# A change to a kernel

A Trainium2 kernel in raw Bass. Each change is traced through the code before it is run; then its result is given, and at the end why.

## The inputs

From the reference program:

~~~python
D_MODEL = 1024
BATCH = 1
SEQ = 1024
DEPTH = 1
DSA_HEADS = D_MODEL // 128
DSA_HEAD_DIM = 64
DSA_LATENT = D_MODEL // 8
IDX_HEADS = 4
IDX_DIM = 32
TOPK_MAX = 256
DIFF_HEADS = D_MODEL // 256
DIFF_QK_DIM = 64
DIFF_V_DIM = 2 * DIFF_QK_DIM
DSA_OUT = DSA_HEADS * DSA_HEAD_DIM
DIFF_OUT = DIFF_HEADS * DIFF_V_DIM
MIX_WIDTH = DSA_OUT + DIFF_OUT
IN_SPLITS = (DSA_HEADS * DSA_HEAD_DIM,
             DSA_LATENT,
             IDX_HEADS * IDX_DIM,
             IDX_DIM,
             IDX_HEADS,
             DIFF_HEADS * 2 * DIFF_QK_DIM,
             DIFF_HEADS * 2 * DIFF_QK_DIM,
             DIFF_HEADS * DIFF_V_DIM)
IN_WIDTH = sum(IN_SPLITS)
Q_BLOCK = 128
N_GROUPS = 4
EXPERTS_PER_GROUP = 8
N_EXPERTS = N_GROUPS * EXPERTS_PER_GROUP
EXPERT_TOPK = 2
D_EXPERT = D_MODEL // 4
EPS = 1e-6
kernel_name = "hybrid_dsa_diffattn_hmoe_block"
_drawn_inputs = setup_inputs
def setup_inputs(seed: int = 0) -> dict:
    key = jax.random.key(seed)
    ks = jax.random.split(key, 26)
    f32 = jnp.float32
    D = D_MODEL
    def nrm(k, shape, std):
        return jax.random.normal(k, shape, f32) * std
    def gain(k, shape):
        return 1.0 + 0.05 * jax.random.normal(k, shape, f32)
    return {
        "x": nrm(ks[0], (BATCH, SEQ, D), 1.0),
        "c": nrm(ks[1], (BATCH, D), 1.0),
        "w_ada": nrm(ks[2], (DEPTH, D, 6 * D), 0.5 * D ** -0.5),
        "b_ada": nrm(ks[3], (DEPTH, 6 * D), 0.02),
        "g_attn": gain(ks[4], (DEPTH, D)),
        "w_in": nrm(ks[5], (DEPTH, D, IN_WIDTH), D ** -0.5),
        "g_kv": gain(ks[6], (DEPTH, DSA_LATENT)),
        "w_uk": nrm(ks[7], (DEPTH, DSA_HEADS, DSA_LATENT, DSA_HEAD_DIM), DSA_LATENT ** -0.5),
        "w_uv": nrm(ks[8], (DEPTH, DSA_HEADS, DSA_LATENT, DSA_HEAD_DIM), DSA_LATENT ** -0.5),
        "lam_q1": nrm(ks[9], (DEPTH, DIFF_QK_DIM), 0.1),
        "lam_k1": nrm(ks[10], (DEPTH, DIFF_QK_DIM), 0.1),
        "lam_q2": nrm(ks[11], (DEPTH, DIFF_QK_DIM), 0.1),
        "lam_k2": nrm(ks[12], (DEPTH, DIFF_QK_DIM), 0.1),
        "g_sub": gain(ks[13], (DEPTH, DIFF_V_DIM)),
        "w_out": nrm(ks[14], (DEPTH, MIX_WIDTH, D), MIX_WIDTH ** -0.5),
        "g_moe": gain(ks[15], (DEPTH, D)),
        "w_group": nrm(ks[16], (DEPTH, D, N_GROUPS), D ** -0.5),
        "b_group": nrm(ks[17], (DEPTH, N_GROUPS), 0.01),
        "w_router": nrm(ks[18], (DEPTH, D, N_EXPERTS), D ** -0.5),
        "b_router": nrm(ks[19], (DEPTH, N_EXPERTS), 0.01),
        "w_gate": nrm(ks[20], (DEPTH, N_EXPERTS, D, D_EXPERT), D ** -0.5),
        "w_up": nrm(ks[21], (DEPTH, N_EXPERTS, D, D_EXPERT), D ** -0.5),
        "w_down": nrm(ks[22], (DEPTH, N_EXPERTS, D_EXPERT, D), D_EXPERT ** -0.5),
        "g_final": gain(ks[23], (D,)),
    }
def setup_inputs(seed=0):
    import zlib
    import numpy as np
    out = dict(_drawn_inputs(seed))
    spreads = {}
    factors = {'g_kv': 7.386,
     'lam_q1': 8.0,
     'lam_k1': 8.0,
     'lam_k2': 43.744,
     'g_sub': 5.134,
     'g_moe': 3.457,
     'b_group': 8.0,
     'b_router': 8.0,
     'lam_q2': 8.0}
    for name, (base, spread) in spreads.items():
        noise = np.random.default_rng([zlib.crc32(name.encode()), seed]).standard_normal(out[name].shape)
        drawn = base * np.exp(spread * noise) if base else spread * noise
        out[name] = __import__('jax').numpy.asarray(drawn.astype(out[name].dtype))
    for name, factor in factors.items():
        out[name] = (out[name] * factor).astype(out[name].dtype)
    return out
~~~

## The kernel

This version passes the check below. Parts that the changes do not touch are left out, as marked.

~~~python
import math
from contextlib import ExitStack
import concourse.bass as bass
from concourse import mybir
F32 = mybir.dt.float32
I32 = mybir.dt.int32
U32 = mybir.dt.uint32
BF16 = mybir.dt.bfloat16
ALU = mybir.AluOpType
ACT = mybir.ActivationFunctionType
AX_X = mybir.AxisListType.X
P = 128
BANK = 512
# ... lines 14 to 37 left out
def hybrid_layer(nc, x, c, w_ada, b_ada, g_attn, w_in, g_kv, w_uk, w_uv, lam_q1, lam_k1, lam_q2, lam_k2,
                 g_sub, w_out, g_moe, w_group, b_group, w_router, b_router, w_gate, w_up, w_down, g_final, out):
    _, S, D = x.shape
    T = S // P
    KC = D // P
    _, NH, LAT, DH = w_uk.shape
# ... lines 44 to 46 left out
    NE = w_router.shape[2]
    EPG = NE // NG
    NR = NG + NE
# ... lines 50 to 56 left out
    NDIFF = DIFF // DV
    TOPK = min(256, S // 4)
    T0 = TOPK // P
    EPS = 1e-6
    LAM0 = 0.8 - 0.6 * math.exp(0.0)
    NEG = -1e30
# ... lines 63 to 69 stand in the diff
    NOV = 30
    SPILLED = 6
    EARLY = 4
    IN_X = 2
    CHUNKS = [a for a in SEQ for _ in range(CAPS[a])]
    NSTEP = len(CHUNKS) // 4
    NT = NSTEP + NOV
# ... lines 77 to 82 left out
    UNITS = 4
# ... lines 84 to 92 left out
    parts, last_use = [], {}
# ... lines 94 to 116 left out
    y_dram = nc.dram_tensor("expert_rows", [2 * S, D], F32, kind="Internal").ap()
    ctx = ExitStack()
    with ctx:
        def sb(name, shape, dt=F32):
            return ctx.enter_context(nc.sbuf_tensor(name, shape, dt))
        def sem(name):
            return ctx.enter_context(nc.semaphore(name))
# ... lines 124 to 136 left out
        HT = sb("HT", [P, KC, S])
        QKV = sb("QKV", [P, 6 * 4096])
        X = sb("X", [P, 8192])
        SC = sb("SC", [P, SCW])
        BIAS = sb("BIAS", [P, 3, S])
        W7 = sb("W7", [P, 4 * S])
        R = sb("R", [P, S])
        ident = sb("ident", [P, P])
        ones = sb("ones", [P, P])
        earlier = sb("earlier", [P, P])
# ... lines 147 to 160 left out
        cact32 = sb("cact32", [P, KC, 32])
# ... lines 162 to 165 left out
        ss = sb("ss", [P, 4 * T])
# ... lines 167 to 171 left out
        wgr = sb("wgr", [P, KC, NR])
# ... lines 173 to 182 left out
        logits = sb("logits", [P, T, NR])
# ... lines 184 to 190 left out
        ovi = sb("ovi", [P, NOV + 2], I32)
        PS = ctx.enter_context(nc.psum_tensor("PS", [P, 8, BANK], F32))
# ... lines 193 to 196 left out
        lst, dst_rows = (SC[:, 4 * S + NT * i:4 * S + NT * (i + 1)].bitcast(I32) for i in range(2))
# ... lines 198 to 205 left out
        XT = X[:, :].rearrange("p (t d) -> p t d", t=T)
# ... lines 207 to 217 left out
        HF = HT[:, :, :].rearrange("p k n -> p (k n)")
# ... lines 219 to 253 left out
        ranked, rank_ps, rank_read, runs = sem("ranked"), sem("rank_ps"), sem("rank_read"), sem("runs")
# ... lines 255 to 258 left out
        lam_ready, lam_exp, op_sb = sem("lam_ready"), sem("lam_exp"), sem("op_sb")
        cols_ps, cols_sb, cexp_done, cact_done = sem("cols_ps"), sem("cols_sb"), sem("cexp_done"), sem("cact_done")
        sq_done, rstd_done, xn_done = sem("sq_done"), sem("rstd_done"), sem("xn_done")
        rstd_lat, rstd_x2, rstd_out = 3, 3, 3 + T
# ... lines 263 to 274 left out
        dchain, sel_done = sem("dchain"), sem("sel_done")
# ... lines 276 to 280 left out
        act_in = sem("act_in")
# ... lines 282 to 287 left out
        oh_done, route_done = sem("oh_done"), sem("route_done")
        gu_in = [sem(f"gu_in{i}") for i in range(GUS)]
        dn_in = [sem(f"dn_in{i}") for i in range(DNS)]
        xg_in = [sem(f"xg_in{i}") for i in range(2)]
        y_out = [sem(f"y_out{i}") for i in range(2)]
# ... lines 293 to 299 stand in the diff
                 QKV[:, 12288:16384], SC[:, 0:4096]]
        dn_at = [QKV[:, 4096:6144], QKV[:, 10240:12288], QKV[:, 18432:20480], QKV[:, 16384:18432], X[:, 4096:6144],
                 X[:, 6144:8192], BIAS[:, 0:2, :].rearrange("p a n -> p (a n)")]
# ... lines 303 to 321 stand in the diff
        pairs = lat_v[:, 256:512]
        ovc = lat_v[:, 256:256 + 5 * NE].rearrange("p (a e) -> p a e", e=NE)
        chosen, tally = (BIAS[:, 0, T * NE * i:T * NE * (i + 1)].rearrange("p (t e) -> p t e", t=T) for i in range(2))
        em, fell, gk = BIAS[:, 0, 512:512 + NE], BIAS[:, 0, 544:544 + NE], BIAS[:, 0, 576:576 + NG]
        past_row, slot_row = BIAS[:, 0, 640:768], BIAS[:, 0, 768:896]
        iota_last, iota_128, iota_1 = gkv[:, :], gsub[:, 0:NOV + 1], gsub[:, 64:64 + NOV]
# ... lines 328 to 330 left out
        low_tok, high_tok = by_slot(R[:, 0:8 * NSTEP], NSTEP), by_slot(R[:, 160:160 + 16 * NSTEP], 2 * NSTEP)
# ... lines 332 to 337 left out
        weight_is = R[:, 160:160 + 24 * NSTEP].bitcast(BF16).rearrange("p (k t a n) -> p k t a n", k=2, t=T, a=3)
# ... lines 339 to 346 left out
        def gate_up_load(sp, e, b, halves=(0, 1)):
# ... lines 348 to 353 left out
        passed, tables_set = sem("passed"), sem("tables_set")
# ... lines 355 to 360 stand in the diff
            eng.sem_inc(passed, 1)
        block = ctx.enter_context(nc.Block())
        @block.sync
        def _(sp):
            sp.dma_start(vrows[0:MODC, :], b_ada[0, 0:2 * D].rearrange("(j p) -> j p", p=P)).then_inc(vec_in, 16)
            for i, v in enumerate((c, g_attn)):
# ... lines 367 to 379 left out
            def b_load(r):
                sp.dma_start(brow[:, r % 2, :], b_ada[:, BANK * (4 + r):BANK * (5 + r)]).then_inc(b_in[r % 2], 16)
# ... lines 382 to 408 left out
            for r in range(NROW):
# ... lines 410 to 413 left out
                sp.dma_start(mod_dram[:, BANK * r:BANK * (r + 1)], mrow[r % 4]).then_inc(row_out[r % 4], 16)
# ... lines 415 to 419 left out
            for i in range(4, HALVES // 2):
# ... lines 421 to 426 stand in the diff
                sp.wait_ge(row_out[i], 4 * NROW)
            for i, src in enumerate((mod_dram[0, D:2 * D], mod_dram[0, 2 * D:3 * D], g_moe[0])):
# ... lines 429 to 431 left out
            sp.dma_start(gate_row, mod_dram[:, 0:D].partition_broadcast(P).rearrange("p o n -> p (o n)")
                         ).then_inc(vec_in, 16)
            sp.wait_ge(pv_done, GROUPS[NA])
            for t in range(T):
                sp.dma_start(XT[:, t, :], x_d[t]).then_inc(x_in[min(t, 1)], 16)
# ... lines 437 to 444 left out
            for t in range(SPILLED):
# ... lines 446 to 449 left out
                elif t == EARLY + 1:
# ... lines 451 to 453 left out
                    sp.wait_ge(op_sb, 2 * EARLY)
# ... lines 455 to 470 left out
            sp.wait_ge(route_done, 1)
# ... lines 472 to 476 left out
            sp.wait_ge(sel_ps, 5)
# ... lines 478 to 483 stand in the diff
                    for w in freed(n, GUS):
                        gate_up_load(sp, expert_of(w), w % GUS)
                if n >= 1:
# ... lines 487 to 492 stand in the diff
                e = sp.value_load(ovi[0:1, bass.ds(j, 1)], min_val=0, max_val=NE - 1)
                gate_up_load(sp, e, b)
                down_load(sp, e, b)
            with sp.If(n_ov > 0):
# ... lines 497 to 500 left out
                with sp.Fori(0, NOV // 2) as i:
                    for b in range(2):
                        with sp.If(n_ov > 2 * i + b):
                            sp.wait_ge(y_sb, 4 * i + 2 * (NSTEP + b + 1))
# ... lines 505 to 518 stand in the diff
            link = Chain(pool, pchain)
            pool.memset(ident[:, :], 0.0).then_inc(pchain, 1)
            pool.memset(earlier[:, :], 1.0).then_inc(pchain, 1)
            link.n = 2
            pool.wait_ge(pchain, 2)
            pool.affine_select(out=ident[:, :], in_=ident[:, :], compare_op=ALU.not_equal, fill=1.0, base=0,
                               pattern=[[-1, P]], channel_multiplier=1).then_inc(consts, 1)
            pool.memset(ones[:, :], 1.0).then_inc(consts, 1)
            pool.affine_select(out=earlier[:, :], in_=earlier[:, :], compare_op=ALU.is_ge, fill=0.0, base=-1,
                               pattern=[[1, P]], channel_multiplier=-1).then_inc(consts, 1)
            pool.memset(neghalf[:, :], -0.5).then_inc(consts, 1)
            pool.memset(part32[:, :], 1.0 / 32).then_inc(consts, 1)
            for odd, step in enumerate((1, -1)):
                pool.iota(iota_p[:, :].rearrange("p (g q o s) -> p q g o s", g=2, q=2, o=8)[:, odd],
                          pattern=[[2 * ROWS, 2], [step, 8], [8, 4]], base=(ROWS + 7) * odd, channel_multiplier=0,
                          allow_small_or_imprecise_dtypes=True).then_inc(consts, 1)
            pool.iota(tok1[:, :], pattern=[[0, 1]], base=1, channel_multiplier=1,
                      allow_small_or_imprecise_dtypes=True).then_inc(consts, 1)
            pool.iota(first_tok[:, :], pattern=[[S, 2], [P, T]], base=0, channel_multiplier=0,
                      allow_small_or_imprecise_dtypes=True).then_inc(consts, 1)
            pool.iota(iota_t[:, :], pattern=[[1, NT]], base=0, channel_multiplier=0,
                      allow_small_or_imprecise_dtypes=True).then_inc(consts, 1)
            pool.iota(tok[:, :], pattern=[[P, T]], base=0, channel_multiplier=1,
                      allow_small_or_imprecise_dtypes=True).then_inc(consts, 1)
            link(pool.iota(R[:, :], pattern=[[1, S]], base=P - S, channel_multiplier=-1,
                           allow_small_or_imprecise_dtypes=True))
            pool.affine_select(out=R[:, :], in_=R[:, :], compare_op=ALU.is_ge, fill=NEG, base=S - P,
                               pattern=[[-1, S]], channel_multiplier=1).then_inc(consts, 1)
            def rstd(col, n, width, scale=1.0):
                link(pool.tensor_scalar(ss[:, col:col + n], ss[:, col:col + n], 1.0 / width, EPS, ALU.mult, ALU.add))
                return pool.tensor_tensor(ss[:, col:col + n], ss[:, col:col + n], neghalf[:, 0:n], ALU.pow)
            for half in range(2):
                pool.wait_ge(sq_done, T // 2 * (half + 1))
                rstd(T // 2 * half, T // 2, D).then_inc(rstd_done, 1)
            pool.wait_ge(w_in_out, 16)
            pool.tensor_copy(WD[:, :, 0:LAT], WI[:, :, 0:LAT]).then_inc(wcopy, 1)
            pool.tensor_copy(WD[:, :, LAT:LAT + IH], WI[:, :, NIDX - IH:NIDX]).then_inc(wcopy, 1)
# ... lines 556 to 561 stand in the diff
                pool.wait_ge(ix_acc, IH * (i + 1))
                diag = SC[:, sc_off[t] + P * t:sc_off[t] + P * (t + 1)]
                pool.affine_select(out=diag, in_=diag, compare_op=ALU.is_ge, fill=LOW, base=0,
                                   pattern=[[-1, P]], channel_multiplier=1).then_inc(ix_mask, 1)
# ... lines 566 to 586 left out
            for t in range(T):
                pool.wait_ge(x2_sq, t + 1)
                rstd(2 * T + t, 1, D).then_inc(rstd_done, 1)
            def gather(n):
                if n >= 2:
                    pool.wait_ge(t_ps, n - 1)
                if n >= HELD:
                    m = n - HELD
                    pool.wait_ge(y_out[m % 2], 16 * (m // 2 + 1))
                pool.indirect_dma_start(out=held[n % HELD], out_offset=None, in_=h2_dram,
                                        in_offset=bass.IndirectOffsetOnAxis(ap=lst[:, n:n + 1].bitcast(U32), axis=0),
                                        bounds_check=S - 1, oob_is_err=False).then_inc(xg_in[n % 2], 16)
            def scatter(n):
# ... lines 600 to 606 stand in the diff
                pool.tensor_copy(idx[:, b:b + 1], lst[:, bass.ds(n, 1)]).then_inc(idx_done, 1)
                pool.tensor_copy(idx[:, b + 2:b + 3], dst_rows[:, bass.ds(n, 1)]).then_inc(idx_done, 1)
# ... lines 609 to 612 left out
                pool.indirect_dma_start(out=held[ob], out_offset=None, in_=h2_dram,
                                        in_offset=bass.IndirectOffsetOnAxis(ap=idx[:, b:b + 1].bitcast(U32), axis=0),
                                        bounds_check=S - 1, oob_is_err=False).then_inc(xg_in[ob], 16)
                pool.wait_ge(y_sb, 4 * i + 2 * (NSTEP + b + 1))
                settle(pool)
# ... lines 618 to 630 stand in the diff
                scatter(n)
            n_ov = pool.value_load(ovi[0:1, NOV:NOV + 1], min_val=0, max_val=NOV)
# ... lines 633 to 650 stand in the diff
        def _(act):
            act.wait_ge(cols_sb, 1)
            act.activation(cexp[:, :], cols[:, MODC:MODC + KC], ACT.Exp, scale=-1.0).then_inc(cexp_done, 1)
            for t in range(T):
# ... lines 655 to 657 left out
                act.activation(BIAS[:, 2, :], XT[:, t, :], ACT.Square, accum_out=ss[:, t:t + 1]).then_inc(sq_done, 1)
            for g in range(2 * KC):
                half, j = g // KC, g % KC
                if g not in xt_on_dve:
                    act.wait_ge(xt_ps, g + 1)
                    act.activation(HT[:, j, BANK * half:BANK * (half + 1)], PS[:, g % 4, :], ACT.Copy).then_inc(xt_act, 1)
# ... lines 664 to 669 left out
            act.dma_start(wuk[:, :, :], w_uk[0].rearrange("h c d -> c h d")).then_inc(act_in, 16)
            act.dma_start(wuv[:, :, :], w_uv[0].rearrange("h c d -> c h d")).then_inc(act_in, 16)
# ... lines 672 to 692 left out
            def keep_projected(p):
# ... lines 694 to 699 left out
                if slab < UNITS:
                    scale = qscale[:, slab:slab + 1]
                else:
                    scale = DH ** -0.5 * 2.0 ** (8 * (slab - UNITS + 1) // NDIFF) if slab < 2 * UNITS else 1.0
# ... lines 704 to 825 left out
            def ev_t(e, b):
# ... lines 827 to 829 left out
                for c_ in range(KC // 2):
                    at = slice(P * c_, P * (c_ + 1))
                    end = act.activation(hgT[b][:, at], PS[:, 0, at], ACT.Identity, bias=modc[:, 0, c_:c_ + 1],
                                         scale=gm[:, c_:c_ + 1])
# ... lines 834 to 853 left out
            act.wait_ge(route_done, 2)
            n_ov = act.value_load(ovi[0:1, NOV:NOV + 1], min_val=0, max_val=NOV)
            with act.If(n_ov > 0):
                with act.Fori(0, NOV // 2) as i:
                    for b in range(2):
                        with act.If(n_ov > 2 * i + b):
                            n = 2 * i + (NSTEP + b)
                            ev_t(n, over(b))
# ... lines 862 to 878 stand in the diff
            link = Chain(dve, dchain)
# ... lines 880 to 886 left out
            dve.tensor_copy(cact32[:, :, :], cact[:, :].unsqueeze(2).to_broadcast([P, KC, 32])).then_inc(cact_done, 1)
            dve.wait_ge(consts, 12)
            link(dve.tensor_reduce(fold[:, 0:ID], ident[:, :].rearrange("p (g n) -> p n g", g=4), AX_X, ALU.add))
            dve.tensor_copy(fold[:, ID:P].rearrange("p (g n) -> p g n", g=3),
                            fold[:, 0:ID].unsqueeze(1).to_broadcast([P, 3, ID])).then_inc(fold_done, 1)
            for u in range(UNITS):
                for m in range(2):
                    dve.memset(qscale[DH * m:DH * (m + 1), u:u + 1], DH ** -0.5 * 2.0 ** (8 * (2 * u + m + 1) // NH)
                               ).then_inc(dchain, 1)
            link.n += 2 * UNITS
            link(dve.tensor_scalar(cols[:, KC:2 * KC], cols[:, KC:2 * KC], 1.0, None, ALU.add))
            for t in range(T):
                dve.wait_ge(rstd_done, t // (T // 2) + 1)
                dve.tensor_scalar(XT[:, t, :], XT[:, t, :], ss[:, t:t + 1], None, ALU.mult).then_inc(xn_done, 1)
            def ada_sums(b, count):
# ... lines 902 to 906 left out
                dve.sem_inc(count, 1)
# ... lines 908 to 1169 left out
            def one_hots(chain, q0, n, tiles, slots, cols, got, rows, ready):
                reach, counted, row = cols
# ... lines 1172 to 1227 left out
            for t in range(T + 1):
                if t < T:
                    for h in range(2):
# ... lines 1231 to 1241 left out
                        if n < 2 * EARLY:
                            dve.tensor_tensor(proj[:, h, :], PS[:, n % 4, :], gate_row[:, part], ALU.mult
                                              ).then_inc(op_sb, 1)
                        else:
                            dve.wait_ge(out_row_in, 16)
                            by_block = lambda a: a.rearrange("p (k n) -> p k n", n=P)
                            dve.tensor_tensor(by_block(proj[:, h, :]), by_block(PS[:, n % 4, :]),
                                              gate_late[:, KC // 2 * h:KC // 2 * (h + 1), :], ALU.mult).then_inc(op_sb, 1)
                        dve.wait_ge(op_sb, n + 1)
# ... lines 1251 to 1254 left out
                        ins = dve.tensor_tensor(XT[:, t, part], proj[:, h, :], XT[:, t, part], ALU.add)
# ... lines 1256 to 1258 left out
                        dve.wait_ge(wgr_ready, 2)
                    route(t - 1)
# ... lines 1261 to 1283 stand in the diff
                link(dve.reciprocal(pg, pg))
                link(dve.tensor_scalar(w1, e2, 1.0, None, ALU.add))
# ... lines 1286 to 1288 left out
                root = ss[:, 2 * T:2 * T + T]
# ... lines 1290 to 1298 left out
            def spread_weights(low, tiles, out_):
                for a in range(3):
                    end = dve.scalar_tensor_tensor(out=out_[:, :, :, a, :], in0=low, scalar=0.0,
                                                   in1=weight_part[a].unsqueeze(3).to_broadcast([P, 2, T, tiles]),
                                                   op0=ALU.is_gt, op1=ALU.mult)
                    end.then_inc(weights_at, 1)
# ... lines 1305 to 1307 left out
            def place_overflow():
# ... lines 1309 to 1325 left out
                dve.tensor_scalar(lst[:, NSTEP:NT], PS[:, 3, 0:NOV], -1.0, None, ALU.add).then_inc(ov_list, 1)
                dve.tensor_scalar(dst_rows[:, NSTEP:NT], PS[:, 3, NOV:2 * NOV], -1.0, None, ALU.add).then_inc(ov_chain, 1)
# ... lines 1328 to 1333 left out
                dve.sem_inc(ov_list, 1)
# ... lines 1335 to 1339 left out
            def ev_y(e, buf, weight, is_first, counted):
                for h in range(2):
# ... lines 1342 to 1346 left out
                    dve.scalar_tensor_tensor(out=held[buf][:, part], in0=held[buf][:, part], scalar=is_first,
                                             in1=PS[:, 5 + h, :], op0=ALU.mult, op1=ALU.add).then_inc(y_sb, 1)
            def ev_t(e, b):
# ... lines 1350 to 1354 left out
                    end = dve.tensor_scalar(hgT[b][:, P * c_:P * (c_ + 1)], PS[:, 1, at], gm[:, c_:c_ + 1],
                                            modc[:, 0, c_:c_ + 1], ALU.mult, ALU.add)
# ... lines 1357 to 1369 stand in the diff
                if n + 2 < NSTEP:
                    ev_t(n + 2, n % 2)
# ... lines 1372 to 1382 stand in the diff
                        with dve.If(n_ov > 2 * i + b):
                            ev_t(2 * i + (NSTEP + b), over(b))
                            ev_hid(2 * i + (NSTEP + b), over(b), 6 * i + 3 * (NSTEP + b))
# ... lines 1386 to 1415 stand in the diff
            pe.wait_ge(consts, 12)
            pe.wait_ge(vec_in, 16 * 3)
            nv = MODC + 2 * KC
            pe.transpose(PS[:, 6, 0:nv], vrows, ident[0:nv, 0:nv]).then_inc(cols_ps, 1)
            def turn_x(half, js):
                pe.wait_ge(xn_done, 4 * half + 4)
                for j in js:
                    g = KC * half + j
                    if g >= 4 and g - 4 in xt_on_dve:
                        pe.wait_ge(xt_dve, xt_on_dve.index(g - 4) + 1)
# ... lines 1426 to 1678 left out
            def choose(q):
# ... lines 1680 to 1686 left out
                pe.matmul(at, earlier[:, :], chosen[:, q, :], start=(q == 0), stop=True).then_inc(rank_ps, 1)
# ... lines 1688 to 1697 left out
            def send_places():
                pe.wait_ge(op_sb, 2 * EARLY + 2)
                pe.wait_ge(ranked, 2)
                pe.matmul(PS[:, 1, 0:NE], tok[0:NE, 0:1].to_broadcast([NE, P]), place[:, 4 + NE:4 + 2 * NE], start=True,
                          stop=True).then_inc(sel_ps, 1)
                for i in range(2):
                    pe.wait_ge(ranked, 3 + i)
                    end = pe.matmul(PS[:, 0, NE * i:NE * (i + 1)], place[:, 2 + i:3 + i].to_broadcast([NE, P]),
                                     ident[0:NE, 0:NE], start=True, stop=True)
# ... lines 1707 to 1713 stand in the diff
                if t == 0:
                    pe.wait_ge(cols_sb, 2)
                    pe.wait_ge(wgr_in, 32)
                    for j in range(KC):
                        end = pe.matmul(PS[:, 7, 0:NR], mcol[:, j:j + 1].to_broadcast([P, P]), wgr[:, j, :],
                                         start=(j == 0), stop=(j == KC - 1))
                    end.then_inc(cols_ps, 1)
                if 1 <= t <= T:
                    q = t - 1
                    pe.wait_ge(x2_half, 2 * q + 2)
                    for h in range(2):
                        if q:
                            pe.wait_ge(h2T_sb, 2 * (q - 1) + h + 1)
                        for i in range(4):
# ... lines 1728 to 1733 stand in the diff
                    if t == EARLY + 1:
                        pe.wait_ge(runs, EARLY)
# ... lines 1736 to 1742 left out
                if 1 <= t <= T:
# ... lines 1744 to 1748 left out
                    for j in range(KC):
                        end = pe.matmul(PS[:, 6, 0:NR], h2T[:, q % 2, P * j:P * (j + 1)],
                                         wgr[:, j, :], start=(j == 0), stop=(j == KC - 1))
                    end.then_inc(lg_ps, 1)
                if t >= T:
                    choose(t - 2)
                if t == T:
# ... lines 1756 to 1762 stand in the diff
            keep_warm(6)
            pe.wait_ge(oh_done, 12)
            list_tokens(2, EARLY + 2, T, NSTEP, row_is, low_tok, high_tok, first=False).then_inc(sel_ps, 1)
            keep_warm(14)
            pe.wait_ge(route_done, 1)
# ... lines 1768 to 1775 left out
            def gate_up(e, b, parts, arrived):
                pe.wait_ge(t_sb, 2 * e + 2)
                for w, count in arrived:
                    pe.wait_ge(gu_in[w], 2 * count)
# ... lines 1780 to 1820 left out
            list_weights(6, 0, NSTEP, row_is, weight_is).then_inc(sel_ps, 1)
# ... lines 1822 to 1830 left out
            pe.wait_ge(route_done, 2)
            n_ov = pe.value_load(ovi[0:1, NOV:NOV + 1], min_val=0, max_val=NOV)
            with pe.If(n_ov > 0):
# ... lines 1834 to 1836 left out
                list_weights(3, 2 * NOV, NOV, ov_row_is, ov_weight_is).then_inc(sel_ps, 1)
                with pe.Fori(0, NOV // 2) as i:
                    for b in range(2):
                        with pe.If(n_ov > 2 * i + b):
# ... lines 1841 to 1843 left out
                            gate_up(n, over(b), [(b, 0, 4)], [(b, came(GUS))])
                            turn_hidden(n, over(b))
                            down_proj(n, over(b), [(b, 0, 4)], [(b, came(DNS))])
            def add_into(i, stationary, rows, start, stop):
                for h in range(2):
# ... lines 1849 to 1858 stand in the diff
    import numpy as _np
    import concourse.bacc as _bacc
# ... lines 1861 to 1873 left out
~~~

## The check

Each version is built for the chip and then run in the instruction-level simulator with its race detector on. The run must end, and the outputs must be finite and agree with the reference within bounds. A version can fail by a data race, a semaphore race, a deadlock, NaN or inf, wrong values, a read of memory that it has not written, or a refusal by the build. The simulator fills memory that was never written with NaN and refuses most reads of bytes that still belong to an earlier tile.

## Change 1, to the kernel above

~~~diff
--- before.py
+++ after.py
@@ -63,7 +63,7 @@
     LOW = -3.0e38
     FIXED = 0
     CAPS = [10, 5, 4, 4, 4, 4] + [3] * 7 + [2] * 9 + [1] * 10
-    SEQ = [25, 26, 5, 23, 3, 12, 31, 14, 29, 20, 0, 7, 9, 16, 17, 6, 27, 4, 28, 19, 21, 8, 13, 11, 18, 30, 1, 10, 2, 24, 22, 15]
+    SEQ = [10, 22, 30, 15, 24, 7, 0, 31, 18, 27, 9, 21, 29, 16, 12, 20, 19, 6, 14, 11, 5, 28, 17, 23, 3, 1, 8, 2, 25, 26, 13, 4]
     ROWS = 32
     GUS = 7
     DNS = 7
@@ -293,7 +293,8 @@
         idx_done, t_ps, t_sb, gu_ps, sg_done, hid_done, ht_ps, ht_sb, dn_ps, y_sb, rows_out = (
             sem(n) for n in ("idx_done", "t_ps", "t_sb", "gu_ps", "sg_done", "hid_done", "ht_ps",
                              "ht_sb", "dn_ps", "y_sb", "rows_out"))
-        yg_in = [sem(f"yg_in{i}") for i in range(T)]
+        yg_in = [sem(f"yg_in{i}") for i in range(4)]
+        yg_ahead, yg_again, marked, y_last = sem("yg_ahead"), sem("yg_again"), sem("marked"), sem("y_last")
         cb_done, fin_sq, fin_done, fin_out, mix_ps = (
             sem(n) for n in ("cb_done", "fin_sq", "fin_done", "fin_out", "mix_ps"))
         gu_at = [QKV[:, 0:4096], QKV[:, 6144:10240], QKV[:, 20480:24576], W7[:, :], X[:, 0:4096],
@@ -303,19 +304,36 @@
         WGU = [w.rearrange("p (g c n) -> p c g n", g=2, c=KC) for w in gu_at]
         WDN = [w.rearrange("p (c n) -> p c n", c=2) for w in dn_at]
         HELD = 5
-        held = [HF[:, a:a + 1024] for a in (0, 1024, 7168, 4096, 5120)]
+        held = [HF[:, a:a + 1024] for a in (7168, 0, 1024, 4096, 5120)]
         hgT = [HF[:, 2048 + 1024 * i:3072 + 1024 * i] for i in range(2)]
         sg = [HF[:, 6144 + 256 * i:6400 + 256 * i] for i in range(2)]
         hh_done, x2_half = sem("hh_done"), sem("x2_half")
         hidT = [HF[:, 6656 + 256 * i:6912 + 256 * i] for i in range(2)]
-        gfin = BIAS[:, 2, :]
-        mixed = (0, 2, 4, 6)
+        gfin = HF[:, 3072:3072 + D]
+        AHEAD, NLATE = 4, 3
+        LATE = NSTEP - NLATE
+        read = (4, 5, 6, 7)
+        last = (0, 1, 4, 5, 2, 6, 3, 7)
+        summed = (0, 1, 4, 5, 2, 6, 3, 7)
+        squared = HF[:, 6144:6144 + D]
+        wgr_room = wgr[:, :, :].rearrange("p k n -> p (k n)")
+        cact_room = cact32[:, :, :].rearrange("p k n -> p (k n)")
+        mark_room = [BIAS[:, 2, P * i:P * (i + 1)] for i in range(1, 8)] + [wgr_room[:, P * i:P * (i + 1)] for i in range(2)]
+        mark_room += [cact_room[:, 0:P], earlier[:, :], BIAS[:, 2, 0:P]]
+        marks = [mark_room[NLATE * i:NLATE * (i + 1)] for i in range(AHEAD)]
+        zero_rows = W7[:, D:2 * D]
+        iota_tok = BIAS[:, 2, 0:P]
+        late_tok = logits[:, :, :].rearrange("p t n -> p (t n)")[:, 2 * NT + 5 * T + NLATE:2 * NT + 5 * T + NLATE * (1 + AHEAD)].rearrange(
+            "p (i j) -> p i j", j=NLATE)
+        late_dst = logits[:, :, :].rearrange("p t n -> p (t n)")[:, 2 * NT + 5 * T:2 * NT + 5 * T + NLATE]
         logit_room = logits[:, :, :].rearrange("p t n -> p (t n)")
         row_weight, row_first = logit_room[:, 0:NT], logit_room[:, NT:2 * NT]
         weight_part = [logit_room[:, 2 * NT + T * a:2 * NT + T * (a + 1)].bitcast(BF16).rearrange("p (k t) -> p k t", k=2)
                        for a in range(3)]
         weight_rest = logit_room[:, 2 * NT + 3 * T:2 * NT + 5 * T].rearrange("p (k t) -> p k t", k=2)
-        yg = [[QKV[:, D * (2 * i + k):D * (2 * i + k + 1)] for k in range(2)] for i in range(T)]
+        assert max(last_use[25], last_use[26]) < LATE and GUS == 7 and DNS == 7
+        yg_home = [X[:, 2048 * i:2048 * (i + 1)] for i in range(4)] + [QKV[:, 2048 * i:2048 * (i + 1)] for i in range(4)]
+        yg = [[a[:, D * k:D * (k + 1)] for k in range(2)] for a in yg_home]
         pick = wuk[:, :, :].rearrange("p h d -> p (h d)").rearrange("p (k t e) -> p k t e", k=2, t=T)
         lat_v = wuv[:, :, :].rearrange("p h d -> p (h d)")
         rank_sb = lat_v[:, 0:T * NE].rearrange("p (t e) -> p t e", t=T)
@@ -355,6 +373,8 @@
         weights_at = sem("weights_at")
         def over(b):
             return (NSTEP + b) % 2
+        def scattered(b):
+            return len(range(b, LATE, 2))
         def uses(b):
             return len(range(b, NSTEP, 2))
         def settle(eng):
@@ -421,6 +441,11 @@
                 slab_load(i)
             sp.dma_start(wgr[:, :, 0:NG], w_group[0].rearrange("(j p) n -> p j n", p=P)).then_inc(wgr_in, 16)
             sp.dma_start(wgr[:, :, NG:NR], w_router[0].rearrange("(j p) n -> p j n", p=P)).then_inc(wgr_in, 16)
+            sp.wait_ge(tables_set, 2 * NE + 1)
+            for t in range(AHEAD):
+                for k in range(2):
+                    row = S * k + P * t
+                    sp.dma_start(y_dram[row:row + P, :], zero_rows).then_inc(yg_ahead, 16)
             sp.wait_ge(qk_done, NA)
             sp.dma_start(wo, w_out[0].rearrange("(k p) n -> p k n", p=P)).then_inc(w_in_out, 16)
             for i in range(4):
@@ -478,6 +503,10 @@
             sp.dma_start(out_row, mod_dram[:, 3 * D:4 * D].partition_broadcast(P).rearrange("p o n -> p (o n)")
                          ).then_inc(out_row_in, 16)
             down_load(sp, expert_of(6), 6)
+            def expert_rows(t, landed):
+                for k in range(2):
+                    row = S * k + P * t
+                    sp.dma_start(yg[t][k], y_dram[row:row + P, :]).then_inc(landed, 16)
             for n in range(NSTEP + 1):
                 if n < NSTEP:
                     sp.wait_ge(gu_ps, n + 1)
@@ -487,6 +516,11 @@
                     sp.wait_ge(dn_ps, 2 * n)
                     for w in freed(n - 1, DNS):
                         down_load(sp, expert_of(w), w % DNS)
+                    if n == LATE:
+                        for b in range(2):
+                            sp.wait_ge(y_out[b], 16 * scattered(b))
+                        for t in range(AHEAD):
+                            expert_rows(t, yg_in[t])
             sp.wait_ge(route_done, 2)
             n_ov = sp.value_load(ovi[0:1, NOV:NOV + 1], min_val=0, max_val=NOV)
             def overflow_load(j, b):
@@ -505,14 +539,17 @@
                             settle(sp)
                             with sp.If(n_ov > 2 * i + (b + 2)):
                                 overflow_load(2 * i + (b + 2), b)
+                sp.wait_ge(rows_out, 1)
+                sp.wait_ge(marked, NLATE * AHEAD + AHEAD)
+                for t in range(AHEAD):
+                    expert_rows(t, yg_again)
+            sp.wait_ge(marked, NLATE * AHEAD + AHEAD)
             sp.wait_ge(rows_out, 1)
-            for t in range(T):
-                for k in range(2):
-                    row = S * k + P * t
-                    sp.dma_start(yg[t][k], y_dram[row:row + P, :]).then_inc(yg_in[t], 16)
-            for t in range(T):
-                sp.wait_ge(fin_done, t + 1)
-                sp.dma_start(out[0, P * t:P * (t + 1), :], XT[:, t, :]).then_inc(fin_out, 16)
+            for i, t in enumerate(read):
+                expert_rows(t, yg_in[i])
+            for i, t in enumerate(last):
+                sp.wait_ge(fin_done, i + 1)
+                sp.dma_start(out[0, P * t:P * (t + 1), :], yg[t][0]).then_inc(fin_out, 16)
             sp.wait_ge(fin_out, 16 * T)
         @block.gpsimd
         def _(pool):
@@ -556,6 +593,7 @@
             for a in range(NE):
                 pool.memset(tables[:, 0, a:a + 1], float(ROWS * CAPS[a])).then_inc(tables_set, 1)
                 pool.memset(tables[:, 1, a:a + 1], float(ROWS * CHUNKS.index(a))).then_inc(tables_set, 1)
+            pool.memset(zero_rows, 0.0).then_inc(tables_set, 1)
             pool.wait_ge(lat_sq, T)
             rstd(T, T, LAT).then_inc(rstd_done, 1)
             for i, t in enumerate(sel_tiles):
@@ -600,7 +638,8 @@
                 pool.wait_ge(y_sb, 2 * n + 2)
                 pool.indirect_dma_start(out=y_dram, out_offset=bass.IndirectOffsetOnAxis(
                                             ap=dst_rows[:, n:n + 1].bitcast(U32), axis=0), in_=held[n % HELD], in_offset=None,
-                                        bounds_check=2 * S - 1, oob_is_err=False).then_inc(y_out[n % 2], 16)
+                                        bounds_check=2 * S - 1, oob_is_err=False
+                                        ).then_inc(y_out[n % 2] if n < LATE else y_last, 16)
             def overflow_rows(n, i, b):
                 ob = over(b)
                 pool.wait_ge(t_ps, n - 1)
@@ -618,13 +657,16 @@
                 pool.indirect_dma_start(out=y_dram, out_offset=bass.IndirectOffsetOnAxis(
                                             ap=idx[:, b + 2:b + 3].bitcast(U32), axis=0), in_=held[ob], in_offset=None,
                                         bounds_check=2 * S - 1, oob_is_err=False).then_inc(y_out[ob], 16)
-                pool.wait_ge(y_out[ob], i * 16 + 16 * (uses(ob) + 1))
+                pool.wait_ge(y_out[ob], i * 16 + 16 * (scattered(ob) + 1))
             pool.wait_ge(route_done, 1)
             for i in range(2):
                 pool.wait_ge(h2_out[i], 16 * (T // 2))
             for n in range(4):
                 gather(n)
+            pool.iota(iota_tok, pattern=[[1, P]], base=1, channel_multiplier=0,
+                      allow_small_or_imprecise_dtypes=True).then_inc(tables_set, 1)
             pool.wait_ge(route_done, 2)
+            pool.wait_ge(yg_ahead, 32 * AHEAD)
             for n in range(NSTEP):
                 if n + 4 < NSTEP:
                     gather(n + 4)
@@ -633,18 +675,20 @@
             with pool.If(n_ov > 0):
                 pool.wait_ge(ov_list, 2)
                 for b in range(2):
-                    pool.wait_ge(y_out[b], 16 * uses(b))
+                    pool.wait_ge(y_out[b], 16 * scattered(b))
+                pool.wait_ge(y_last, 16 * NLATE)
                 with pool.Fori(0, NOV // 2) as i:
                     for b in range(2):
                         with pool.If(n_ov > 2 * i + b):
                             overflow_rows(2 * i + (NSTEP + b), i, b)
                             settle(pool)
             for b in range(2):
-                pool.wait_ge(y_out[b], 16 * uses(b))
+                pool.wait_ge(y_out[b], 16 * scattered(b))
+            pool.wait_ge(y_last, 16 * NLATE)
             pool.sem_inc(rows_out, 1)
-            for t in range(T):
+            for i, t in enumerate(last):
                 mean = ss[:, 3 * T + t:3 * T + t + 1]
-                pool.wait_ge(fin_sq, t + 1)
+                pool.wait_ge(fin_sq, i + 1)
                 link(pool.tensor_tensor(mean, mean, eps_row[:, t:t + 1], ALU.add))
                 pool.tensor_tensor(mean, mean, neghalf[:, 0:1], ALU.pow).then_inc(rstd_done, 1)
         @block.scalar
@@ -862,17 +906,12 @@
                             ev_sg(n, over(b))
                             ev_h(n, over(b))
             act.dma_start(gfin, g_final.partition_broadcast(P)).then_inc(act_in, 16)
-            for t in range(T):
-                if t in mixed:
-                    i = mixed.index(t)
-                    act.wait_ge(mix_ps, i + 1)
-                    whole = PS[:, 2 * i:2 * i + 2, :].rearrange("p a n -> p (a n)")
-                else:
-                    act.wait_ge(cb_done, t // 2 + 1)
-                    whole = XT[:, t, :]
-                if t:
-                    act.wait_ge(fin_sq, t)
-                act.activation(HF[:, 0:D], whole, ACT.Square, scale=D ** -0.5,
+            for n, t in enumerate(last):
+                act.wait_ge(cb_done, summed.index(t) + 1)
+                whole = yg[t][0]
+                if n:
+                    act.wait_ge(fin_sq, n)
+                act.activation(squared, whole, ACT.Square, scale=D ** -0.5,
                                accum_out=ss[:, 3 * T + t:3 * T + t + 1]).then_inc(fin_sq, 1)
         @block.vector
         def _(dve):
@@ -1261,23 +1300,9 @@
             place_tokens(EARLY + 2, 2)
             dve.wait_ge(sel_ps, 4)
             dve.tensor_scalar(lst[:, 0:NSTEP], PS[:, 2, 0:NSTEP], -1.0, None, ALU.add).then_inc(route_done, 1)
-            dve.tensor_scalar(dst_rows[:, 0:NSTEP], PS[:, 2, NSTEP:2 * NSTEP], -1.0, None, ALU.add).then_inc(dchain, 1)
-            link.n += 1
             dve.tensor_tensor(gx[:, :, :], logits[:, :, 0:NG], vg.unsqueeze(2).to_broadcast([P, T, NG]), ALU.subtract
                               ).then_inc(e2_in, 1)
             dve.tensor_tensor(e2, v2, v1, ALU.subtract).then_inc(e2_in, 1)
-            dve.wait_ge(rank_ps, T + 1)
-            dve.memset(zeros, 0.0).then_inc(dchain, 1)
-            link.n += 1
-            link(dve.tensor_copy(rank_sb, rank))
-            link(dve.scalar_tensor_tensor(out=ni, in0=count, scalar=float(P - 1), in1=cap, op0=ALU.add,
-                                          op1=ALU.subtract))
-            link(dve.tensor_scalar(ni, ni, 7, None, ALU.arith_shift_right))
-            link(dve.tensor_scalar(n_over, ni, 0.0, None, ALU.max))
-            link(dve.tensor_tensor_scan(ov_end, zeros, n_over, 0.0, ALU.add, ALU.add))
-            link(dve.tensor_tensor(ov_base, ov_end, n_over, ALU.subtract))
-            link(dve.tensor_copy(ovi[:, NOV:NOV + 1], ov_end[:, NE - 1:NE]))
-            dve.sem_inc(route_done, 1)
             def weigh_experts():
                 dve.wait_ge(route_exp, 2)
                 link(dve.tensor_reduce(pg, gx[:, :, :], AX_X, ALU.add))
@@ -1357,13 +1382,36 @@
                 end.then_inc(t_sb, 1)
             dve.wait_ge(modc_set, 1)
             weigh_experts()
+            spread_weights(low_tok, NSTEP, weight_is)
             link(dve.tensor_scalar(row_first[:, 0:NSTEP], PS[:, 2, NSTEP:2 * NSTEP], float(S) + 0.5, None, ALU.is_lt))
-            spread_weights(low_tok, NSTEP, weight_is)
+            dve.tensor_scalar(dst_rows[:, 0:LATE], PS[:, 2, NSTEP:NSTEP + LATE], -1.0, None, ALU.add).then_inc(dchain, 1)
+            link.n += 1
+            link(dve.tensor_scalar(late_dst, PS[:, 2, LATE:NSTEP], P * AHEAD + 0.5, None, ALU.is_ge))
+            link(dve.tensor_tensor(late_dst, late_dst, PS[:, 2, NSTEP + LATE:2 * NSTEP], ALU.mult))
+            link(dve.tensor_scalar(dst_rows[:, LATE:NSTEP], late_dst, -1.0, None, ALU.add))
+            link(dve.tensor_copy(late_tok[:, 0, :], PS[:, 2, LATE:NSTEP]))
+            for i in range(1, AHEAD):
+                link(dve.tensor_scalar(late_tok[:, i, :], PS[:, 2, LATE:NSTEP], float(-P * i), None, ALU.add))
             ev_t(0, 0)
+            dve.wait_ge(rank_ps, T + 1)
+            dve.memset(zeros, 0.0).then_inc(dchain, 1)
+            link.n += 1
+            link(dve.tensor_copy(rank_sb, rank))
+            link(dve.scalar_tensor_tensor(out=ni, in0=count, scalar=float(P - 1), in1=cap, op0=ALU.add,
+                                          op1=ALU.subtract))
+            link(dve.tensor_scalar(ni, ni, 7, None, ALU.arith_shift_right))
+            link(dve.tensor_scalar(n_over, ni, 0.0, None, ALU.max))
+            link(dve.tensor_tensor_scan(ov_end, zeros, n_over, 0.0, ALU.add, ALU.add))
+            link(dve.tensor_tensor(ov_base, ov_end, n_over, ALU.subtract))
+            link(dve.tensor_copy(ovi[:, NOV:NOV + 1], ov_end[:, NE - 1:NE]))
+            dve.sem_inc(route_done, 1)
             dve.wait_ge(sel_ps, 5)
             link(keep_weights(0, PS[:, 6, 0:3 * NSTEP], NSTEP))
             ev_hid(0, 0, 0)
             ev_t(1, 1)
+            def add_pair(t):
+                dve.wait_ge(yg_in[t], 32)
+                dve.tensor_tensor(yg[t][0], yg[t][0], yg[t][1], ALU.add).then_inc(marked, 1)
             for n in range(NSTEP):
                 if n + 1 < NSTEP:
                     ev_hid(n + 1, (n + 1) % 2, 3 * n + 1)
@@ -1372,11 +1420,21 @@
                 if n == 0:
                     dve.wait_ge(out_row_in, 32)
                 ev_y(n, n % HELD, row_weight[:, n:n + 1], row_first[:, n:n + 1], 3 * n + (2 if n + 1 < NSTEP else 1))
+                if n == 3:
+                    dve.wait_ge(tables_set, 2 * NE + 2)
+                if 3 <= n < 3 + NLATE * AHEAD:
+                    i, j = divmod(n - 3, NLATE)
+                    dve.tensor_scalar(marks[i][j], iota_tok, late_tok[:, i, j:j + 1], None, ALU.is_equal).then_inc(marked, 1)
+                if n == NSTEP - 2:
+                    add_pair(0)
+            for t in range(1, AHEAD):
+                add_pair(t)
             dve.wait_ge(route_done, 2)
             n_ov = dve.value_load(ovi[0:1, NOV:NOV + 1], min_val=0, max_val=NOV)
             with dve.If(n_ov > 0):
                 for b in range(2):
-                    dve.wait_ge(y_out[b], 16 * uses(b))
+                    dve.wait_ge(y_out[b], 16 * scattered(b))
+                dve.wait_ge(y_last, 16 * NLATE)
                 place_overflow()
                 with dve.Fori(0, NOV // 2) as i:
                     for b in range(2):
@@ -1386,30 +1444,40 @@
                             dve.wait_ge(idx_done, 8 * i + 4 * (b + 1))
                             ev_y(2 * i + (NSTEP + b), over(b), ov_scale[:, b:b + 1], ov_scale[:, b + 2:b + 3],
                                  6 * i + 3 * (NSTEP + b) + 1)
-            dve.wait_ge(act_in, 48)
+                dve.wait_ge(yg_again, 32 * AHEAD)
+                for t in range(AHEAD):
+                    dve.tensor_tensor(yg[t][0], yg[t][0], yg[t][1], ALU.add).then_inc(yg_again, 1)
+                dve.wait_ge(yg_again, 33 * AHEAD)
+            dve.sem_inc(marked, 1)
+            def mix(t):
+                dve.wait_ge(mix_ps, t + 1)
+                dve.wait_ge(marked, NLATE * AHEAD + t + 1)
+                dve.tensor_tensor(yg[t][0], yg[t][0], PS[:, 2 * t:2 * t + 2, :].rearrange("p a n -> p (a n)"),
+                                  ALU.add).then_inc(cb_done, 1)
             def combine(t):
                 y1, y2 = yg[t]
-                dve.wait_ge(yg_in[t], 32)
-                dve.tensor_tensor(XT[:, t, :], y1, y2, ALU.add).then_inc(cb_done, 1)
+                dve.wait_ge(yg_in[read.index(t)], 64)
+                dve.tensor_tensor(y1, y1, y2, ALU.add).then_inc(cb_done, 1)
             def finish(t):
-                whole = XT[:, t, :]
-                if t in mixed:
-                    i = mixed.index(t)
-                    whole = PS[:, 2 * i:2 * i + 2, :].rearrange("p a n -> p (a n)")
-                dve.wait_ge(rstd_done, rstd_out + t + 1)
-                dve.scalar_tensor_tensor(out=XT[:, t, :], in0=whole, scalar=ss[:, 3 * T + t:3 * T + t + 1], in1=gfin,
+                dve.wait_ge(rstd_done, rstd_out + last.index(t) + 1)
+                dve.scalar_tensor_tensor(out=yg[t][0], in0=yg[t][0], scalar=ss[:, 3 * T + t:3 * T + t + 1], in1=gfin,
                                          op0=ALU.mult, op1=ALU.mult).then_inc(fin_done, 1)
-            combine(1)
+            mix(0)
+            dve.wait_ge(act_in, 48)
             finish(0)
-            combine(3)
+            mix(1)
+            combine(4)
             finish(1)
+            combine(5)
+            finish(4)
+            mix(2)
+            finish(5)
+            combine(6)
+            mix(3)
             finish(2)
-            combine(5)
-            finish(3)
-            finish(4)
-            finish(5)
             combine(7)
             finish(6)
+            finish(3)
             finish(7)
         @block.tensor
         def _(pe):
@@ -1707,7 +1775,8 @@
                 end.then_inc(sel_ps, 1)
             def keep_warm(n):
                 for _ in range(n):
-                    pe.matmul(PS[:, 3, 0:2 * P], ident[:, :], HT[:, KC - 1, BANK:BANK + 2 * P], start=True, stop=True)
+                    pe.matmul(PS[:, 3, 0:2 * P].rearrange("p (a n) -> p a n", a=2), ident[:, :],
+                              ident[:, :].unsqueeze(1).to_broadcast([P, 2, P]), start=True, stop=True)
             for t in range(T + 2):
                 if t < T:
                     project_out(2 * t)
@@ -1728,6 +1797,9 @@
                             end = pe.transpose(PS[:, 4 + h, P * i:P * (i + 1)],
                                                 XT[:, q, P * (4 * h + i):P * (4 * h + i + 1)], ident[:, :])
                         end.then_inc(h2T_ps, 1)
+                    if t == T:
+                        pe.wait_ge(op_sb, 2 * T)
+                        keep_warm(2)
                 if 2 <= t < T:
                     if t != EARLY + 2:
                         choose(t - 2)
@@ -1756,7 +1828,7 @@
                     pe.wait_ge(op_sb, 2 * T)
                     pe.wait_ge(oh_done, 8)
                     list_tokens(2, 0, EARLY + 2, NSTEP, row_is, low_tok, high_tok, last=False)
-                    keep_warm(5)
+                    keep_warm(8)
             pe.wait_ge(runs, T)
             pe.wait_ge(rank_read, 3)
             pe.matmul(PS[:, 7, T * NE:(T + 1) * NE], ones[:, :], tally[:, T - 1, :], start=True, stop=True).then_inc(rank_ps, 1)
@@ -1849,10 +1921,14 @@
                     end = pe.matmul(PS[:, 2 * i + h, :], stationary, rows[:, BANK * h:BANK * (h + 1)], start=start,
                                      stop=stop)
                 return end
-            for i, t in enumerate(mixed):
-                pe.wait_ge(yg_in[t], 32)
-                add_into(i, ident[:, :], yg[t][0], True, False)
-                add_into(i, ident[:, :], yg[t][1], False, True).then_inc(mix_ps, 1)
+            for i in range(AHEAD):
+                if i == 2:
+                    pe.wait_ge(marked, NLATE * AHEAD + AHEAD + 1)
+                for j in range(NLATE):
+                    pe.wait_ge(marked, NLATE * i + j + 1)
+                    pe.wait_ge(y_sb, 2 * (LATE + j + 1))
+                    end = add_into(i, marks[i][j], held[(LATE + j) % HELD], j == 0, j == NLATE - 1)
+                end.then_inc(mix_ps, 1)
 _INS = ["x", "c", "w_ada", "b_ada", "g_attn", "w_in", "g_kv", "w_uk", "w_uv", "lam_q1", "lam_k1", "lam_q2", "lam_k2",
         "g_sub", "w_out", "g_moe", "w_group", "b_group", "w_router", "b_router", "w_gate", "w_up", "w_down", "g_final"]
 def kernel(**inputs):
~~~

### Trace

**Step 1. Hunks in order.**
- SEQ: new expert order, so CHUNKS and last_use move.
- Semaphores: yg_in shrinks to 4; yg_ahead, yg_again, marked and y_last are new.
- Layout: held is permuted; gfin is HF 3072:4096 and squared is HF 6144:7168. Marks go in BIAS[:,2], wgr, cact32 and earlier; zero_rows is W7[:,1024:2048]; late_tok and late_dst go in logits; yg is X 0:8192 plus QKV 0:8192.
- `scattered(b)` is added.
- SP: zero DMAs to y_dram, early row reads at LATE, rereads after overflow, outputs from yg.
- Pool: zero memset, y_last, iota_tok, waits, `last` order.
- ACT: one kind of square, scratch moved.
- DVE: dst_rows and the overflow count move; late tables, marks, add_pair, mix, combine and finish.
- PE: keep_warm operand and counts; mark matmuls into banks 0 to 7.

**Step 2. SEQ and the X buffers.** CAPS sums to 80, so NSTEP=20 and LATE=17. Are the X slots free at LATE? Slots 4 and 5 last hold positions 25 and 26. Cumulative units before position 25 are 60. Expert 1 takes units 60..64 (steps 15, 16), and expert 8 takes 65..67 (step 16). By position the assert sees 16 < 17. Keyed by expert id, 25 and 26 would give step 18 and the assert would fire; the filling lines are left out. Slots and `expert_of(w)` work by position, and slots 4 and 5 are exactly positions 25 and 26, which supports the first reading. At n=17 SP has waited `dn_ps` 34, so steps 0..16 are done before X is overwritten.

**Step 3. held.** Late chunks 17, 18, 19 use held[2], [3], [4], at HF 1024, 4096 and 5120. over(0)=0 and over(1)=1, at HF 7168 and 0, so overflow never overwrites late rows. The last gather, n=19, waits for scatter 14; that count stays on y_out. scattered(0)=9 and scattered(1)=8; y_last receives 3 x 16 = 48, as waited. The overflow wait for i=0 is 16*(9+1) or 16*(8+1), which agrees.

**Step 4. Late destinations.** Token+1 at least 512.5 keeps tokens 512 and up; others multiply to 0 and become -1. As uint32 that exceeds 2S-1 and is dropped, the same value as an empty slot. Rows of tiles 0..3 whose chunk is late therefore stay as the zero DMAs left them. Those count 8 x 16 = 128 = `32 * AHEAD`, and Pool waits for it before any scatter. Early reads cover rows 0..511 and 1024..1535; scatters 17..19 write only other rows. The byte sets are disjoint.

**Step 5. Marks.** late_tok[i] is token+1-128i and iota_tok is 1..128. Token 130 in tile 1 gives 3, column 2: right. Empty slots give 0 or less and match nothing. Could 0 times an unwritten row yield NaN? HF was HT and is fully written, so an empty row holds finite data. The logits offsets are 140:143 and 143:155 of 288. wgr supplies 288 columns for 256, and cact32 supplies 256. marks[3][2] overwrites iota_tok in place at n=14, its last use.

**Step 6. The marked counter.** n=3..14 gives 12; add_pair(0) at n=18 gives 13; the rest give 16; `dve.sem_inc(marked, 1)` gives 17. PE waits 1..6, then 17, then 7..12. Without overflow, may sem_inc land before add_pair(3) completes? The Trainium skill says a sequencer-only increment may precede completion. Then SP's wait for 16 could pass early; its next DMAs write QKV only, and add_pair has already passed its yg_in wait. mix(2) and mix(3) need mix_ps 3, which needs all 17. mix(1) follows finish(0), which follows a completed mix(0). No value goes wrong, though a strict counter check could object. In the overflow branch yg_again at 132 holds it back.

**Step 7. PSUM.** The mark matmuls for i=0 write banks 0 and 1 and finally wait y_sb 40, so ev_y's reads of banks 5 and 6 are finished before i=2 and i=3. In overflow the wait for 17 covers the later ev_y. mix reads one PSUM operand and one SBUF operand, legal on VectorE. start is set at j=0 in each bank. keep_warm(2) rewrites bank 3 after `op_sb` 2T; its ident operand no longer touches HF 7168, the new held[0].

**Step 8. Moved DVE block.** The overflow count now reads bank 7 after ev_t(0,0). turn_hidden(0) needs ev_hid(0), which follows. gate_up(0) may run alongside; its bank is in left-out lines, so this cannot be closed fully. Pool's scatter waits route_done 2, after the chained dst_rows writes. PE's rank_ps comes before its route_done 1 wait, so no cycle forms.

**Step 9. gfin and squared.** gfin covers hgT[1]. ACT issues it after its own ev_sg of the last step, which needs that step's gate_up. squared covers sg and hidT; ACT waits cb_done 1, reached through mix_ps after down_proj. Both are ordered.

**Step 10. Final order.** DVE sums 0,1,4,5,2,6,3,7 and finishes 0,1,4,5,2,6,3,7, matching summed and last. yg_in reaches 64 for tiles 4..7, as waited. finish writes yg[t][0] after rstd, so after ACT's read. QKV 0:8192 is loaded after rows_out, which implies y_sb 40.

**Step 11. zero_rows in W7.** Who orders the DMA reads of W7 1024:2048 against the later weight load into gu_at[3]? yg_ahead is new, so no left-out line waits on it, and the only waiter is Pool before scatters. The weight load is on the same SP queue. The skill says that within one engine's queue a later completion implies the earlier descriptor has finished reading; that covers descriptors on one ring only, and the partition split is the same for both 128-partition transfers. A compute write into W7 in between would be unprotected, as would an earlier reader of W7 when Pool clears it. Those users are left out. This remains the least covered access.

**Step 12. Weighing.** Indices, counts, capacity, row algebra and overflow all agree. Open are W7's reuse (a data race if it exists), the bank 7 read, and the marked increment. None is shown to fail by printed lines. The riskiest new access is the zero_rows read, closed only by the shared SP queue and its read ordering. A pass is the forecast, with a data race as the main alternative.

Verdict before the run: it passes the check (chance of passing: 62 in 100).

### Result

The version failed with a semaphore race.

~~~text
SemaphoreRace: SP (I-1415) waits for semaphore $243 marked >= 16, which can be met by DVE (I-6429) (incremented it to 13), DVE (I-6439) (incremented it to 14), DVE (I-6441) (incremented it to 15), DVE (I-6443) (incremented it to 16) and also by DVE (I-6429) (incremented it to 13), DVE (I-6439) (incremented it to 14), DVE (I-6441) (incremented it to 15), DVE (I-6619) (incremented it to 17): on hardware the wait may pass after either.
~~~

## Trying a fix

Step 6 found this fault: `dve.sem_inc(marked, 1)`, the message's I-6619, can stand in for the last `add_pair` increment, I-6443, in SP's wait for 16. The sequencer increment must follow completion of all sixteen; a DVE wait before it also protects the waits in `mix`.

~~~diff
--- before.py
+++ after.py
@@ -1449,4 +1449,5 @@
                     dve.tensor_tensor(yg[t][0], yg[t][0], yg[t][1], ALU.add).then_inc(yg_again, 1)
                 dve.wait_ge(yg_again, 33 * AHEAD)
+            dve.wait_ge(marked, NLATE * AHEAD + AHEAD)
             dve.sem_inc(marked, 1)
             def mix(t):
~~~

The twelve marks and four `add_pair` sums give exactly 16, all issued earlier on DVE, so the new wait cannot deadlock. The seventeenth increment is then ordered after every increment that SP counts, and the total stays 17 for PE. Both branches reach the wait. The main remaining risk is a hidden data race, chiefly the `zero_rows` DMA reads against later reuse of `W7`, whose loads stand in left-out lines. Chance of passing: 77 in 100.

The patched version passed the check.

The run confirms that the added DVE wait cures the semaphore race; the patched version was not run on a chip. Every part of the change stays. DVE gives up issuing its standalone increment while `add_pair(3)` is in flight. An increment ordered after SP's wait would be safe too. The forecast's risk in `W7` was a guess at left-out lines.

## Why change 1 failed

The deciding rule is the check's semaphore race: an increment that a wait did not count, and that can stand in for one that it counted, is safe only when it is ordered after that wait or after the increments that the wait counted. The standalone increment was ordered after neither. The Trainium skill's PSUM page gives the mechanism: a sequencer-only increment can fire while earlier engine work is in flight. Before the change `marked` did not exist, and `rows_out` and `yg_in` ordered the row reads and sums.

On a chip SP's wait could pass early too, yet the printed code shows no damage. SP then loads only the `QKV` buffers of tiles 4 to 7, while `add_pair(3)` works in `X`. `mix(2)` and `mix(3)` need `mix_ps` of at least 3, hence all 17. No chip run exists.

The trace in hindsight. Step 6 reached the fault and let it go: "No value goes wrong, though a strict counter check could object." It let the absence of a wrong value settle the step, although the check names a semaphore race by itself. It had already written that `sem_inc` may land before `add_pair(3)` completes and that "SP's wait for 16 could pass early", so the printed lines decided the case.

Step 12 then listed "the marked increment" among open points, wrote that "None is shown to fail by printed lines", and ranked a data race in `W7` above it. The patched version keeps the `zero_rows` traffic in `W7` and the moved bank 7 read unchanged, and passes the check, so neither was the simulator's objection. The recounts in steps 2, 3, 5 and 6 (LATE 17, 9 and 8 scatters, 12 marks, 17 in all) hold.

To carry over. Where a standalone `sem_inc` shares a semaphore with completion increments, those of the same engine included, check whether it can stand in for one of them in any wait below the final total. If so, and if it is ordered neither before nor after that wait, it is a semaphore race even when no byte is damaged.
